# A change to a kernel

A Trainium2 kernel in Tile. Each change is traced through the code before it is run; then its result is given, and at the end why.

## The inputs

From the reference program:

~~~python
D_MODEL = 1024
BATCH = 1
SEQ = 1024
DEPTH = 1
GRID_W = 64
CTX_LEN = 256
N_HEADS = 8
N_KV_HEADS = 2
HEAD_DIM = 64
GQA_GROUP = N_HEADS // N_KV_HEADS
ATT_WIDTH = N_HEADS * HEAD_DIM
KV_WIDTH = N_KV_HEADS * HEAD_DIM
CONV_WIDTH = D_MODEL - ATT_WIDTH
CONV_GROUPS = 8
CONV_K = 3
WINDOW = 128
BLOCK = 128
ROPE_THETA = 10000.0
N_EXPERTS = 16
EC_CAPACITY_FACTOR = 2
D_EXPERT = 1024
EPS = 1e-6
IN_WIDTH = ATT_WIDTH + 2 * KV_WIDTH + 3 * CONV_WIDTH
SPLIT_POINTS = [ATT_WIDTH, ATT_WIDTH + KV_WIDTH, ATT_WIDTH + 2 * KV_WIDTH,
                ATT_WIDTH + 2 * KV_WIDTH + CONV_WIDTH, ATT_WIDTH + 2 * KV_WIDTH + 2 * CONV_WIDTH]
kernel_name = "hybrid_dit_swa_shortconv_ecmoe"
_drawn_inputs = setup_inputs
def setup_inputs(seed: int = 0) -> dict:
    key = jax.random.key(seed)
    ks = jax.random.split(key, 17)
    D = D_MODEL
    nrm = jax.random.normal
    f32 = jnp.float32
    return {
        "x": nrm(ks[0], (BATCH, SEQ, D), f32),
        "c": nrm(ks[1], (BATCH, D), f32),
        "ctx": nrm(ks[2], (BATCH, CTX_LEN, D), f32),
        "c_ctx": nrm(ks[3], (D,), f32),
        "w_ada": nrm(ks[4], (DEPTH, D, 6 * D), f32) * (0.5 * D ** -0.5),
        "b_ada": nrm(ks[5], (DEPTH, 6 * D), f32) * 0.01,
        "g_mix": 1.0 + 0.1 * nrm(ks[6], (DEPTH, D), f32),
        "w_in": nrm(ks[7], (DEPTH, D, IN_WIDTH), f32) * D ** -0.5,
        "conv_w": nrm(ks[8], (DEPTH, CONV_K, CONV_WIDTH), f32) * CONV_K ** -0.5,
        "sink": nrm(ks[9], (DEPTH, N_HEADS), f32),
        "w_out": nrm(ks[10], (DEPTH, D, D), f32) * D ** -0.5,
        "g_ffn": 1.0 + 0.1 * nrm(ks[11], (DEPTH, D), f32),
        "w_router": nrm(ks[12], (DEPTH, D, N_EXPERTS), f32) * D ** -0.5,
        "w_gate": nrm(ks[13], (DEPTH, N_EXPERTS, D, D_EXPERT), f32) * D ** -0.5,
        "w_up": nrm(ks[14], (DEPTH, N_EXPERTS, D, D_EXPERT), f32) * D ** -0.5,
        "w_down": nrm(ks[15], (DEPTH, N_EXPERTS, D_EXPERT, D), f32) * D_EXPERT ** -0.5,
        "g_final": 1.0 + 0.1 * nrm(ks[16], (D,), f32),
    }
def setup_inputs(seed=0):
    import zlib
    import numpy as np
    out = dict(_drawn_inputs(seed))
    spreads = {}
    factors = {'ctx': 3.72, 'b_ada': 4.745, 'sink': 8.0, 'g_ffn': 3.268}
    for name, (base, spread) in spreads.items():
        noise = np.random.default_rng([zlib.crc32(name.encode()), seed]).standard_normal(out[name].shape)
        drawn = base * np.exp(spread * noise) if base else spread * noise
        out[name] = __import__('jax').numpy.asarray(drawn.astype(out[name].dtype))
    for name, factor in factors.items():
        out[name] = (out[name] * factor).astype(out[name].dtype)
    return out
~~~

## The kernel

This version passes the check below. Parts that the changes do not touch are left out, as marked.

~~~python
import math
from contextlib import ExitStack
import numpy as np
import concourse.bass as bass
import concourse.tile as tile
from concourse import mybir
from concourse._compat import with_exitstack
F32 = mybir.dt.float32
F32R = mybir.dt.float32r
BF = mybir.dt.bfloat16
I32 = mybir.dt.int32
AF = mybir.ActivationFunctionType
OP = mybir.AluOpType
AX = mybir.AxisListType
ET = mybir.EngineType
D = 1024
S = 1024
CTX = 256
NH = 8
HD = 64
NE = 16
CAP = 128
EPS = 1e-6
NT = S // 128
KC = D // 128
QW = 512
BG0, CG0, HV0 = 768, 1280, 1792
NEG = -1.0e30
NSLOT = 21
NW4 = 6
class Slots:
    def __init__(self, pool, n):
        self.pool = pool
        self.free_list = list(range(n))
        self.count = 0
        self.names = {}
    def get(self, shape, dtype, name, slot=None):
        assert slot is not None or self.free_list, sorted(self.names.values())
        i = self.free_list.pop(0) if slot is None else slot
        self.count += 1
        self.names[i] = name
        t = self.pool.tile([128, 2048], dtype, tag=f"slot{i}", name=f"{name}_{self.count}")
        return shaped(t, shape), i
    def put(self, *slots):
        for s in slots:
            assert s not in self.free_list
            self.free_list.append(s)
            self.names.pop(s, None)
def shaped(t, shape):
    v = t[:, :math.prod(shape)]
    if len(shape) == 2:
        v = v.rearrange("p (a b) -> p a b", a=shape[0])
    elif len(shape) == 3:
        v = v.rearrange("p (a b c) -> p a b c", a=shape[0], b=shape[1])
    return v
def weave(streams):
    left = [[g, 0.0, total] for g, total in streams]
    while left:
        s = min(left, key=lambda q: q[1] / q[2])
        try:
            s[1] += next(s[0])
        except StopIteration:
            left.remove(s)
@with_exitstack
def tile_layer(ctx, tc, x, c, cx, c_ctx, w_ada, b_ada, g_mix, w_in, conv_w, sink, w_out, g_ffn,
# ... lines 66 to 68 left out
    consts = ctx.enter_context(tc.tile_pool(name="consts", bufs=1))
    big = ctx.enter_context(tc.tile_pool(name="big", bufs=1))
    work = ctx.enter_context(tc.tile_pool(name="work", bufs=1))
    psum = ctx.enter_context(tc.tile_pool(name="psum", bufs=1, space=bass.MemoryType.PSUM))
    dram = ctx.enter_context(tc.tile_pool(name="dram", bufs=1, space=bass.MemoryType.DRAM))
    ctx.enter_context(tc.manual_schedule(engines={ET.PE}))
    slots = Slots(big, NSLOT)
# ... lines 76 to 81 left out
    rows_d = dram.tile([4, D], F32, name="rows_d")
    h2_d = dram.tile([S, D], F32, name="h2_d")
    acc_d = dram.tile([S, D], F32, name="acc_d")
    def w4(name, shape=(1024,), dtype=F32):
        return shaped(work.tile([128, 1026 if dtype != BF else 2052], dtype, tag="w4", bufs=NW4, name=name), shape)
    def p2(i, name):
        return psum.tile([128, 2, 512], F32, tag=f"P{i}", name=name)
    def p1(i, name):
        return psum.tile([128, 512], F32, tag=f"C{i}", name=name)
    flip = [0]
    def p1n(name):
        flip[0] ^= 1
        return p1(flip[0], name)
    mm = nc.tensor.matmul
    ident = consts.tile([128, 128], F32, name="ident")
    nc.sync.dma_start(ident, ident_in)
    small = consts.tile([128, 128], F32, name="small")
    nc.sync.dma_start(small[0:8], c.rearrange("o (k p) -> (o k) p", p=128))
    nc.sync.dma_start(small[8:16], c_ctx.rearrange("(k p) -> k p", p=128))
    nc.sync.dma_start(small[16:32], b_ada[:, 0:2 * D].rearrange("o (k p) -> (o k) p", p=128))
    nc.sync.dma_start(small[32:40], g_mix.rearrange("o (k p) -> (o k) p", p=128))
    nc.sync.dma_start(small[40:52], conv_w.rearrange("o t (f p) -> (o t f) p", p=128))
    def load_pair(src, i, name):
        t, s = slots.get((2, D), F32, name)
        nc.sync.dma_start(t, src.rearrange("o (t p) d -> p (o t) d", p=128)[:, 2 * i:2 * i + 2, :])
        return t, s
    ctx_tiles = load_pair(cx, 0, "cxt")
    wa = []
    for k in range(KC):
        t, s = slots.get((2 * D,), F32, "wa")
        nc.sync.dma_start(t, wada_k[k][:, 0:2 * D])
        wa.append((t, s))
    wkv_r, s_wkvr = slots.get((8, 256), F32, "wkvr")
    nc.sync.dma_start(wkv_r, win_v[:, :, QW:768])
    xp = [load_pair(x, i, "xt") for i in range(2)]
    ssq = consts.tile([128, 16], F32, name="ssq")
    rstd = consts.tile([128, 16], F32, name="rstd")
    ntmp = consts.tile([128, 2, 16], F32, name="ntmp")
    ntmi = consts.tile([128, 16], I32, name="ntmi")
    ones_b = consts.tile([128, 128], BF, name="ones_b")
    ones_f = consts.tile([128, 1], F32, name="ones_f")
    nc.vector.memset(ones_b, 1.0)
    nc.vector.memset(ones_f, 1.0)
    smallT = consts.tile([128, 52], F32, name="smallT")
    ps = p1n("ps_small")
# ... lines 127 to 130 left out
    silu_c = consts.tile([128, 16], F32, name="silu_c")
    nc.scalar.activation(silu_c, smallT[:, 0:16], AF.Silu)
    cst = consts.tile([128, 8, 4], F32R, name="cst")
    for j in range(2):
        sl = silu_c[:, 8 * j:8 * j + 8]
        nc.vector.tensor_copy(cst[:, :, 2 * j], sl)
        nc.vector.tensor_tensor(cst[:, :, 2 * j + 1], sl, cst[:, :, 2 * j].bitcast(F32), op=OP.subtract)
    def rms(t, col, junk):
        nc.scalar.activation(junk, t, AF.Square, accum_out=ssq[:, col:col + 1])
        h, a = [ntmp[:, i, col:col + 1] for i in range(2)]
        y = rstd[:, col:col + 1]
        nc.vector.tensor_scalar(h, ssq[:, col:col + 1], 0.5 / D, 0.5 * EPS, op0=OP.mult, op1=OP.add)
        nc.vector.tensor_scalar(ntmi[:, col:col + 1], h.bitcast(I32), 1, None, op0=OP.logical_shift_right)
        nc.vector.tensor_scalar(y.bitcast(I32), ntmi[:, col:col + 1], -1, 0x5f3759df - 0x400000 - 2 ** 31,
                                op0=OP.mult, op1=OP.add)
        for _ in range(3):
            nc.vector.tensor_scalar(a, y, y, h, op0=OP.mult, op1=OP.mult)
            nc.vector.tensor_scalar(y, a, 1.5, y, op0=OP.subtract, op1=OP.mult)
    def norm_pair(pair, cols):
        for i, col in enumerate(cols):
            t = pair[0][:, i]
            rms(t, col, w4("junk"))
            nc.vector.tensor_scalar(t, t, rstd[:, col:col + 1], None, op0=OP.mult)
    def split(name, src, shape):
        hi, s1 = slots.get(shape, F32R, name + "h")
        lo, s2 = slots.get(shape, F32R, name + "l")
        nc.scalar.copy(hi, src)
        nc.vector.tensor_tensor(lo, src, hi.bitcast(F32), op=OP.subtract)
        return hi, lo, s1, s2
    pm = [p2(0, "pm0"), p2(1, "pm1")]
    for k in range(KC):
        t, s = wa[k]
        hi, lo, s1, s2 = split("wa", t, (2 * D,))
        for w, first, last in ((hi, k == 0, False), (lo, False, k == KC - 1)):
            for n in range(4):
                mm(pm[n // 2][:4, n % 2, :], cst[:, k, :], w[:, n * 512:(n + 1) * 512], start=first, stop=last)
        slots.put(s, s1, s2)
        if k == 2:
            norm_pair(ctx_tiles, [8, 9])
    mrow = slots.get((4, 512), F32, "mrow")
    for n in range(4):
        (nc.scalar.copy if n % 2 else nc.vector.tensor_copy)(mrow[0][:4, n], pm[n // 2][:4, n % 2, :])
    sum4 = consts.tile([128, 2], F32, name="sum4")
    nc.vector.tensor_reduce(sum4[:4, 0:1], ident[:4, 0:2], axis=AX.X, op=OP.add)
    nc.vector.tensor_reduce(sum4[:4, 1:2], ident[:4, 2:4], axis=AX.X, op=OP.add)
    pmT = p1n("pmT")
    pmTv = pmT[:, :32].rearrange("p (j two) -> p j two", two=2)
    mflat = mrow[0].rearrange("p a b -> p (a b)")
    for j in range(16):
        mm(pmTv[:, j, :], mflat[:4, j * 128:(j + 1) * 128], sum4[:4, :], start=True, stop=True)
    slots.put(mrow[1])
    mshift = consts.tile([128, 8, 2], F32, name="mshift")
    mscale = consts.tile([128, 8, 2], F32, name="mscale")
    for j in (1, 0):
        nc.vector.tensor_tensor(mshift[:, :, j], pmTv[:, 0:8, j], smallT[:, 16:24], op=OP.add)
        nc.vector.tensor_tensor(mscale[:, :, j], pmTv[:, 8:16, j], smallT[:, 24:32], op=OP.add)
        nc.vector.scalar_tensor_tensor(mscale[:, :, j], mscale[:, :, j], 1.0, gmixT, op0=OP.add, op1=OP.mult)
    sinkb = consts.tile([128, NH], F32, name="sinkb")
    sink8 = consts.tile([128, NH], F32, name="sink8")
    nc.sync.dma_start(sinkb, sink.partition_broadcast(128).rearrange("p o h -> p (o h)"))
    nc.vector.tensor_scalar(sink8, sinkb, 8.0, None, op0=OP.mult)
    def hT_slots(n, name):
        return [slots.get((4, n), F32R, name + a) for a in ("h", "l", "h", "l")]
    def build_hT(tiles, n, j, hT, k):
        ps = p1n("ps_xt")
        for i, t in enumerate(tiles):
            nc.tensor.transpose(ps[:, i * 128:(i + 1) * 128], t[:, k * 128:(k + 1) * 128], ident)
        hf = w4("hf", (n,))
        hi, lo = hT[2 * (k // 4)][0][:, k % 4], hT[2 * (k // 4) + 1][0][:, k % 4]
        if k % 2:
            nc.scalar.activation(hf, ps[:, :n], AF.Identity, scale=mscale[:, k, j:j + 1], bias=mshift[:, k, j:j + 1])
            nc.vector.tensor_copy(hi, hf)
            nc.vector.tensor_tensor(lo, hf, hi.bitcast(F32), op=OP.subtract)
        else:
            nc.vector.tensor_scalar(hf, ps[:, :n], mscale[:, k, j:j + 1], mshift[:, k, j:j + 1],
                                    op0=OP.mult, op1=OP.add)
            nc.scalar.copy(hi, hf)
            nc.gpsimd.tensor_tensor(lo, hf, hi.bitcast(F32), op=OP.subtract)
    def hl(hT, k, tok):
        g, kk = divmod(k, 4)
        return hT[2 * g][0][:, kk, tok], hT[2 * g + 1][0][:, kk, tok]
    kcv, s_kc = slots.get((1536,), F32R, "kcv")
    KCx = kcv[:, 0:1024].rearrange("p (a b c) -> p a b c", a=2, b=2)
    VCx = kcv[:, 1024:1536].rearrange("p (a b) -> p a b", a=2)
    vx, s_vx = slots.get((8, 256), F32R, "vx")
    def kv_out(ps_k, ps_v, kdst, vdst):
        vd = vdst.rearrange("p (a b c) -> p a b c", a=2, b=2)
        vin = ps_v.rearrange("p (a c) -> p a c", a=2)
        nc.scalar.copy(vd[:, :, 0], vin)
        nc.vector.tensor_tensor(vd[:, :, 1], vin, vd[:, :, 0].bitcast(F32), op=OP.subtract)
        kp = w4("kp", (2, 2, 128), F32R)
        kin = ps_k.rearrange("p (a b) -> p a b", a=2)
        for dup in range(2):
            nc.scalar.copy(kp[:, 0, :, dup * 64:dup * 64 + 64], kin)
        for dup in range(2):
            nc.vector.tensor_tensor(kp[:, 1, :, dup * 64:dup * 64 + 64], kin,
                                    kp[:, 0, :, dup * 64:dup * 64 + 64].bitcast(F32), op=OP.subtract)
        pk = p1(2 + flip[0], "pk")
        for a in range(2):
            for b in range(2):
                nc.tensor.transpose(pk[:, (2 * a + b) * 128:(2 * a + b + 1) * 128], kp[:, a, b].bitcast(F32), ident)
        for hl_ in range(2):
            nc.scalar.copy(kdst[hl_], pk[:, hl_ * 256:(hl_ + 1) * 256].rearrange("p (b c) -> p b c", b=2))
    wkv_h, wkv_l, skv1, skv2 = split("wkv", wkv_r, (8, 256))
    slots.put(s_wkvr)
    def proj_kv(hT, tok, ps, k):
        hi, lo = hl(hT, k, tok)
        mm(ps, hi, wkv_h[:, k], start=k == 0, stop=False)
        mm(ps, hi, wkv_l[:, k], start=False, stop=False)
        mm(ps, lo, wkv_h[:, k], start=False, stop=k == KC - 1)
    def build_and_kv(tiles, j, hT, n):
        banks = [p2(i, "ps_kv") for i in range((n + 1) // 2)]
        acc = [banks[i // 2][:, i % 2, 0:256] for i in range(n)]
        for k in range(KC + 1):
            if k < KC:
                build_hT(tiles, n * 128, j, hT, k)
            if k:
                for i in range(n):
                    proj_kv(hT, slice(i * 128, (i + 1) * 128), acc[i], k - 1)
        return acc
    hcT = hT_slots(256, "hcT")
    acc = build_and_kv([ctx_tiles[0][:, i] for i in range(2)], 1, hcT, 2)
    slots.put(ctx_tiles[1])
    ropet = work.tile([128, NT, 3, 32], F32, tag="early", name="ropet")
    nc.sync.dma_start(ropet, rope)
    for i in range(2):
        kv_out(acc[i][:, 0:128], acc[i][:, 128:256], [KCx[:, a, :, i * 128:(i + 1) * 128] for a in range(2)], VCx[:, i])
    slots.put(*[s for _, s in hcT])
    def rotate(ps, n, t):
        v = ps.rearrange("p (h d) -> p h d", d=HD)
        t1 = w4("t1", (n, HD))
        t2 = w4("t2", (n, HD))
        nc.vector.tensor_tensor(t1.rearrange("p h (a b) -> p (h a) b", a=2),
                                ps.rearrange("p (h d) -> p h d", d=32),
                                ropet[:, t:t + 1, 0, :].to_broadcast([128, 2 * n, 32]), op=OP.mult)
        for j, (a, b) in enumerate(((0, 32), (32, 0))):
            nc.vector.tensor_tensor(t2[:, :, a:a + 32], v[:, :, b:b + 32],
                                    ropet[:, t:t + 1, 1 + j, :].to_broadcast([128, n, 32]), op=OP.mult)
        nc.gpsimd.tensor_tensor(t1, t1, t2, op=OP.add)
        return t1
    KX, s_kx = zip(*[slots.get((2, S), F32R, "kx") for _ in range(2)])
    for i in range(2):
        norm_pair(xp[i], [2 * i, 2 * i + 1])
    hT = []
    def half_kv(half):
        hT.append(hT_slots(512, "hT"))
        acc = build_and_kv([xp[2 * half + i // 2][0][:, i % 2] for i in range(4)], 0, hT[half], 4)
        slots.put(xp[2 * half][1], xp[2 * half + 1][1])
        for i in range(4):
            t = 4 * half + i
            t1 = rotate(acc[i][:, 0:128], 2, t)
            kv_out(t1.rearrange("p a b -> p (a b)"), acc[i][:, 128:256],
                   [KX[a][:, :, t * 128:(t + 1) * 128] for a in range(2)], vx[:, t])
    half_kv(0)
    xp += [load_pair(x, 2 + i, "xt") for i in range(2)]
    for i in range(2):
        norm_pair(xp[2 + i], [4 + 2 * i, 5 + 2 * i])
    half_kv(1)
    slots.put(skv1, skv2)
    maskt = work.tile([128, 768], BF, tag="mp", name="maskt")
    nc.sync.dma_start(maskt, amask)
    wq = []
    for g in range(2):
        r, s_ = slots.get((4, 512), F32, "wqr")
        nc.sync.dma_start(r, win_v[:, 4 * g:4 * g + 4, 0:QW])
        wq.append(split("wq", r, (4, 512)))
        slots.put(s_)
    mod_acc = {}
    def mod_row(r):
        acc = w4("acc")
        for k in range(KC):
            wt = w4("wmod")
            nc.sync.dma_start(wt, wada_k[k][:, (2 + r) * D:(3 + r) * D])
            if k == 0:
                nc.vector.tensor_scalar(acc, wt, silu_c[:, 0:1], None, op0=OP.mult)
            else:
                nc.vector.scalar_tensor_tensor(acc, wt, silu_c[:, k:k + 1], acc, op0=OP.mult, op1=OP.add)
        mod_acc[r] = acc
    def mod_sum(r):
        acc = mod_acc.pop(r)
        brow = w4("brow")
        nc.sync.dma_start(brow[0:1], b_ada[:, (2 + r) * D:(3 + r) * D])
        pr = p2(1, "pr")
        for n in range(2):
            mm(pr[:1, n], ones_f, acc[:, n * 512:(n + 1) * 512], start=True, stop=True)
        nc.vector.tensor_tensor(brow[0:1], pr[:1].rearrange("p a b -> p (a b)"), brow[0:1], op=OP.add)
        nc.sync.dma_start(rows_d[r:r + 1, :], brow[0:1])
    qT = []
    qs_of = {}
    def q_proj(t):
        half, i = divmod(t, 4)
        ps = p1(2 + t % 2, "ps_q")
        for k in range(KC):
            hi, lo = hl(hT[half], k, slice(i * 128, (i + 1) * 128))
            g, kk = divmod(k, 4)
            mm(ps, hi, wq[g][0][:, kk], start=k == 0, stop=False)
            mm(ps, hi, wq[g][1][:, kk], start=False, stop=False)
            mm(ps, lo, wq[g][0][:, kk], start=False, stop=k == KC - 1)
        t1 = rotate(ps, 8, t)
        qs = w4("qs", (8, 2, HD), F32R)
        nc.scalar.copy(qs[:, :, 0, :], t1)
        nc.vector.tensor_tensor(qs[:, :, 1, :], t1, qs[:, :, 0, :].bitcast(F32), op=OP.subtract)
        qs_of[t] = qs
    def q_turn(t):
        if t % 2 == 0:
            qT.append(slots.get((2, 8, 128), F32R, "qT"))
        qs = qs_of.pop(t)
        pq = p2(0, "pq")
        pqf = pq.rearrange("p a b -> p (a b)")
        for h in range(8):
            nc.tensor.transpose(pqf[:, h * 128:(h + 1) * 128],
                                qs[:, h].rearrange("p a b -> p (a b)").bitcast(F32), ident)
        nc.scalar.copy(qT[-1][0][:, t % 2].rearrange("p a b -> p (a b)"), pqf)
    for t in range(NT):
        if t % 2 == 0:
            mod_row(t // 2)
        q_proj(t)
        if t:
            q_turn(t - 1)
        if t in (3, 5, 7):
            mod_sum((t - 3) // 2)
    q_turn(NT - 1)
    for r in wq:
        slots.put(r[2], r[3])
    attT = {}
    negm = consts.tile([128, NT, NH], F32, name="negm")
    mx = consts.tile([128, NT, NH], F32, name="mx")
    esum = consts.tile([128, NT, NH], F32, name="esum")
    rec = consts.tile([128, NT, NH], F32, name="rec")
    prob = {}
    def geometry(b):
        blocks = [t for t in (b - 1, b, b + 1) if 0 <= t < NT]
        return blocks, 128 * (2 + len(blocks))
    def scores(u):
        b, hp = divmod(u, 4)
        kv = hp // 2
# ... lines 367 to 402 left out
    def values(u):
        b, hp = divmod(u, 4)
        kv = hp // 2
# ... lines 406 to 410 left out
        def flush():
            pth, js = pending.pop(0)
            for n, j in enumerate(js):
                vt = (VCx[:, j] if j < 2 else vx[:, blocks[j - 2]])[:, kv * 128:(kv + 1) * 128]
                for a in range(2):
                    mm(po, vt, pth[:, a, n * 256:(n + 1) * 256], start=j == 0 and a == 0, stop=j == nb - 1 and a == 1)
            return 0.22 * len(js)
# ... lines 418 to 438 left out
        up = work.tile([64, 2, 128], F32, tag="up", name="up")
# ... lines 440 to 446 left out
    def attention():
        for u in range(4 * NT + 1):
            if u == 2:
                mod_sum(3)
            gens = ([scores(u)] if u < 4 * NT else []) + ([values(u - 1)] if u else [])
            while gens:
                for g in list(gens):
                    try:
                        yield next(g)
                    except StopIteration:
                        gens.remove(g)
# ... lines 458 to 460 left out
    def conv_load(i):
        if i >= 12:
            return
        f, part = divmod(i, 3)
        raw = w4("wcr", (8, 128))
        c0 = conv_col[part] + f * 128
        nc.sync.dma_start(raw, win_v[:, :, c0:c0 + 128])
        wsp, s_w = slots.get((2, 8, 128), F32R, "wcs")
        nc.scalar.copy(wsp[:, 0], raw)
        nc.gpsimd.tensor_tensor(wsp[:, 1], raw, wsp[:, 0].bitcast(F32), op=OP.subtract)
        conv_w_of[i] = (wsp, s_w)
# ... lines 472 to 512 left out
    for r in hT:
        slots.put(*[s for _, s in r])
    def bcast_row(dst, src):
        nc.sync.dma_start(dst, src.partition_broadcast(128))
    rowsb, s_rows1 = slots.get((2, D), F32, "rowsA")
# ... lines 518 to 533 left out
    triu = consts.tile([128, 128], BF, name="triu")
    nc.sync.dma_start(triu, triu_in)
    iota1 = consts.tile([128, 128], F32, name="iota1")
    nc.sync.dma_start(iota1, iota_in[:, 0:128])
    tokid = consts.tile([128, 1], F32, name="tokid")
    nc.sync.dma_start(tokid, iota_in[:, 128:129])
    wr = consts.tile([128, 8, NE], F32, name="wr")
    nc.sync.dma_start(wr, w_router.rearrange("o (k p) e -> p (o k) e", p=128))
    modT = work.tile([24, 128], F32, tag="sa", name="modT")
    for i, src in enumerate((rows_d[1], rows_d[2], g_ffn[0])):
# ... lines 544 to 546 left out
    b2T = consts.tile([128, KC], F32, name="b2T")
    s2T = consts.tile([128, KC], F32, name="s2T")
# ... lines 549 to 554 left out
    lbias = consts.tile([128, NE], F32, name="lbias")
    nc.vector.tensor_copy(lbias, pbias[:, :NE])
    nc.vector.tensor_tensor(wr, wr, s2T.unsqueeze(2).to_broadcast([128, KC, NE]), op=OP.mult)
    aff = consts.tile([128, NT, 32], F32, name="aff")
    nc.vector.memset(aff, 0.0)
    vals = work.tile([128, NT, NE, 8], BF, tag="early", name="vals")
    nc.vector.memset(vals, 0.0)
    res = consts.tile([128, NE], F32, name="res")
    srt = {}
    L = consts.tile([NE, 2, 128], F32, name="L")
# ... lines 565 to 568 left out
        half, i = divmod(t, 4)
        tok = slice(i * 128, (i + 1) * 128)
        ah, s_ah = slots.get((2, 8, 128), F32R, "ah")
        for k0, src in ((0, attT[half][0][:, :, tok]), (4, cvT[0][0][:, :, t * 128:(t + 1) * 128]),
                        (6, cvT[1][0][:, :, t * 128:(t + 1) * 128])):
# ... lines 574 to 576 left out
        xt = w4("xres")
# ... lines 578 to 595 left out
    def finish_h2(t):
        h2, xt = h2_of.pop(t), x2_of.pop(t)
        nc.vector.scalar_tensor_tensor(h2, xt, rstd[:, t:t + 1], S2, op0=OP.mult, op1=OP.mult)
        nc.gpsimd.tensor_tensor(h2, h2, B2, op=OP.add)
        nc.sync.dma_start(h2_d[t * 128:(t + 1) * 128, :], h2)
    def route(t):
        xt = x2_of[t]
# ... lines 603 to 614 left out
        lgT = work.tile([NE, 128], F32, tag="lgT", name="lgT")
# ... lines 616 to 619 left out
        sc = work.tile([128, 4], F32, tag="sc", bufs=2, name="sc")
# ... lines 621 to 627 left out
    def keep_values(t):
        v, a_t = vals[:, t], aff[:, t, 0:NE]
        nc.gpsimd.memset(v[:, :, 0], float(128 * t))
        nc.vector.tensor_copy(v[:, :, 1], tokid[:, 0:1].to_broadcast([128, NE]))
        nc.vector.tensor_copy(v[:, :, 2], a_t)
        nc.vector.tensor_tensor(res, a_t, v[:, :, 2], op=OP.subtract)
        nc.vector.tensor_copy(v[:, :, 3], res)
        nc.vector.tensor_tensor(v[:, :, 4], res, v[:, :, 3], op=OP.subtract)
    def half_cleaners(cur, other, s):
        while s:
            a, b = [v.rearrange("p (n two s) -> p n two s", two=2, s=s) for v in (cur, other)]
            nc.vector.tensor_tensor(b[:, :, 0], a[:, :, 0], a[:, :, 1], op=OP.max)
            nc.vector.tensor_tensor(b[:, :, 1], a[:, :, 0], a[:, :, 1], op=OP.min)
            cur, other = other, cur
            s //= 2
        return cur
    def sort(t0, n):
        P = 32 * n
        pa = p1(1, "pa")
        nc.tensor.transpose(pa[:P, :128], aff[:, t0:t0 + n, :].rearrange("p a b -> p (a b)"), ident)
        a = work.tile([128, 128], F32, tag="sa", name="sa")
        nc.scalar.mul(a[:P, 0:64], pa[:P, 0:64], -1.0)
        nc.scalar.copy(a[:P, 64:128], pa[:P, 64:128])
        s = work.tile([128, 128], F32, tag="ss", bufs=2, name="ss")
# ... lines 652 to 663 left out
    def merge(t):
        xq = work.tile([NE, 128], F32, tag="xq", name="xq")
# ... lines 666 to 687 left out
    def pump(keep):
        while todo and len(slots.free_list) > keep:
            m, e, kk = todo.pop(0)
            t, s = slots.get((2, D), F32, "raw")
            nc.sync.dma_start(t, wsrc[m][0, e, kk * 256:(kk + 1) * 256, :].rearrange("(k p) f -> p k f", p=128))
            loaded[m, e, kk] = (t, s)
    pump(2)
    def steps(*gens):
        for g in gens:
            yield from g
    def merges(ts):
        for t in ts:
            merge(t)
        return
        yield
# ... lines 703 to 719 left out
        for _ in side:
# ... lines 721 to 730 left out
    thr = consts.tile([NE, 1], F32, name="thr")
# ... lines 732 to 734 left out
    M = consts.tile([128, NT, 2, NE], BF, name="M")
# ... lines 736 to 747 left out
    pos = work.tile([128, NT, 2, NE], F32, tag="mp", name="pos")
    nc.vector.tensor_tensor(pos, pfv, M, op=OP.mult)
    nc.vector.tensor_tensor(pos[:, :, 0, :], pos[:, :, 0, :], pos[:, :, 1, :], op=OP.add)
    idx = consts.tile([128, NE], I32, name="idx")
    gate_w = consts.tile([128, NE], F32, name="gate_w")
    onehot = {}
    def choose_mask(e):
        oh = w4("oh", (1024,), BF).rearrange("p (a b) -> p a b", a=NT)
        if e < 2:
            nc.vector.tensor_tensor(oh, iota1[:, None, :].to_broadcast([128, NT, 128]),
                                    pos[:, :, 0, e].unsqueeze(2).to_broadcast([128, NT, 128]), op=OP.is_equal)
        else:
            for t in range(NT):
                nc.gpsimd.tensor_scalar(oh[:, t], iota1, pos[:, t, 0, e:e + 1], None, op0=OP.is_equal)
        onehot[e] = oh
    def choose(e):
        oh = onehot.pop(e)
        pi = p1(0, "pi")
        for t in range(NT):
            mm(pi[:, 0:8], oh[:, t], vals[:, t, e, :], start=t == 0, stop=t == NT - 1)
        got = work.tile([128, 8], F32, tag="got", bufs=2, name="got")
        nc.vector.tensor_copy(got, pi[:, 0:8])
        nc.vector.tensor_tensor(idx[:, e:e + 1], got[:, 0:1], got[:, 1:2], op=OP.add)
        nc.vector.tensor_tensor(got[:, 2:3], got[:, 2:3], got[:, 3:4], op=OP.add)
        nc.vector.tensor_tensor(gate_w[:, e:e + 1], got[:, 2:3], got[:, 4:5], op=OP.add)
    wpairs = [[slots.free_list.pop(0) for _ in range(2)] for _ in range(3)]
    xslots = [slots.free_list.pop(0) for _ in range(3)]
    def transpose_split(src, name):
        s = xslots.pop(0)
        dst, _ = slots.get((2, 8, 128), F32R, name, slot=s)
        for g in range(2):
            ps = p1(g, name + "p")
            for k in range(4):
                nc.tensor.transpose(ps[:, k * 128:(k + 1) * 128], src[:, (4 * g + k) * 128:(4 * g + k + 1) * 128], ident)
            d = dst[:, 0, 4 * g:4 * g + 4].rearrange("p a b -> p (a b)")
            nc.scalar.copy(d, ps)
            nc.vector.tensor_tensor(dst[:, 1, 4 * g:4 * g + 4].rearrange("p a b -> p (a b)"), ps, d.bitcast(F32),
                                    op=OP.subtract)
        return dst, s
# ... lines 787 to 807 left out
    def gather(e):
        xr = w4("xr")
        nc.gpsimd.indirect_dma_start(out=xr, out_offset=None, in_=h2_d[:, :],
                                     in_offset=bass.IndirectOffsetOnAxis(ap=idx[:, e:e + 1], axis=0))
        xrow[e] = xr
    def turn_x(e):
        st[e] = {"x": transpose_split(xrow.pop(e), "xT")}
    def turn_h(e):
        st[e]["hT"] = transpose_split(st[e].pop("h"), "hTt")
    def gate_part(e):
        pg = p2(0, "pg")
        yield from expert_mm("g", e, st[e]["x"][0], [pg[:, 0], pg[:, 1]])
        h = w4("hid")
        nc.scalar.activation(h, pg.rearrange("p a b -> p (a b)"), AF.Silu)
        st[e]["h"] = h
    def up_part(e):
        xT, s_x = st[e]["x"]
        pu = p2(1, "pu")
        yield from expert_mm("u", e, xT, [pu[:, 0], pu[:, 1]])
        xslots.append(s_x)
        h = st[e]["h"]
        nc.vector.tensor_tensor(h, h, pu.rearrange("p a b -> p (a b)"), op=OP.mult)
    def down_part(e):
        hTt, s_h = st.pop(e)["hT"]
        py = [p1(2 + n, "py") for n in range(2)]
        yield from expert_mm("d", e, hTt, py)
        xslots.append(s_h)
        y = w4("yt")
        for n in range(2):
            cols = slice(n * 512, (n + 1) * 512)
            nc.vector.scalar_tensor_tensor(y[:, cols], py[n], gate_w[:, e:e + 1], GT2[:, cols],
                                           op0=OP.mult, op1=OP.mult)
        nc.gpsimd.indirect_dma_start(out=acc_d[:, :], out_offset=bass.IndirectOffsetOnAxis(ap=idx[:, e:e + 1], axis=0),
                                     in_=y, in_offset=None, compute_op=OP.add)
    def run(gen, at=(), do=()):
        for i, _ in enumerate(gen):
            for a, d in zip(at, do):
                if a == i:
                    d()
# ... lines 847 to 863 left out
        def after():
            if e + 2 < NE:
                choose(e + 2)
                gather(e + 2)
                if e + 3 < NE:
                    choose_mask(e + 3)
# ... lines 870 to 878 left out
        xt, s_x = slots.get((D,), F32, "xfin")
# ... lines 880 to 884 left out
def _constants():
    import ml_dtypes
    t = np.arange(S)
    nf = HD // 4
    inv = (np.float32(10000.0) ** (-np.arange(nf, dtype=np.float32) / np.float32(nf))).astype(np.float32)
    ang = np.concatenate([(t // 64).astype(np.float32)[:, None] * inv, (t % 64).astype(np.float32)[:, None] * inv], -1)
    cs, sn = np.cos(ang).astype(np.float32), np.sin(ang).astype(np.float32)
    tab = np.stack([cs, -sn, sn], 1)
    rope = np.ascontiguousarray(tab.reshape(NT, 128, 3, 32).transpose(1, 0, 2, 3)).astype(np.float32)
    q = np.arange(128)[:, None]
    j = np.arange(128)[None, :]
    amask = np.zeros((128, 768), np.float32)
    amask[:, 256:384] = np.where(j >= q, 0.0, NEG)
    amask[:, 512:640] = np.where(j <= q, 0.0, NEG)
    amask = amask.astype(ml_dtypes.bfloat16)
    ident = np.eye(128, dtype=np.float32)
# ... lines 901 to 904 left out
_INS = ['x', 'c', 'ctx', 'c_ctx', 'w_ada', 'b_ada', 'g_mix', 'w_in', 'conv_w', 'sink', 'w_out', 'g_ffn',
        'w_router', 'w_gate', 'w_up', 'w_down', 'g_final']
_OUTS = [((1, 1024, 1024), 'float32')]
def kernel(**inputs):
# ... lines 909 to 915 left out
    for name, a in given:
        arrays[f"in_{name}_dram"] = a
        args.append(nc.dram_tensor(f"in_{name}_dram", a.shape, _mybir.dt.from_np(a.dtype), kind="ExternalInput").ap())
    for i, (shape, dtype) in enumerate(_OUTS):
        dt = _mybir.dt.from_np(np.dtype(dtype))
        args.append(nc.dram_tensor(f"out_{i}_dram", shape, dt, kind="ExternalOutput").ap())
# ... lines 922 to 927 left out
~~~

## The check

Each version is built for the chip and then run in the instruction-level simulator with its race detector on. The run must end, and the outputs must be finite and agree with the reference within bounds. A version can fail by a data race, a semaphore race, a deadlock, NaN or inf, wrong values, a read of memory that it has not written, or a refusal by the build. The simulator fills memory that was never written with NaN and refuses most reads of bytes that still belong to an earlier tile. Tile gives a tile its slot at its first write; tiles of one tag take their slots in the order in which the code first writes them, while other ready work may be reordered; a deadlock over slots is found when the kernel is built.

## Change 1, to the kernel above

~~~diff
--- before.py
+++ after.py
@@ -89,10 +89,15 @@
     def p1(i, name):
         return psum.tile([128, 512], F32, tag=f"C{i}", name=name)
     flip = [0]
-    def p1n(name):
-        flip[0] ^= 1
+    def p1n(name, n=2):
+        flip[0] = (flip[0] + 1) % n
         return p1(flip[0], name)
     mm = nc.tensor.matmul
+    def load_pair(src, i, name):
+        t, s = slots.get((2, D), F32, name)
+        nc.sync.dma_start(t, src.rearrange("o (t p) d -> p (o t) d", p=128)[:, 2 * i:2 * i + 2, :])
+        return t, s
+    ctx_tiles = load_pair(cx, 0, "cxt")
     ident = consts.tile([128, 128], F32, name="ident")
     nc.sync.dma_start(ident, ident_in)
     small = consts.tile([128, 128], F32, name="small")
@@ -101,11 +106,6 @@
     nc.sync.dma_start(small[16:32], b_ada[:, 0:2 * D].rearrange("o (k p) -> (o k) p", p=128))
     nc.sync.dma_start(small[32:40], g_mix.rearrange("o (k p) -> (o k) p", p=128))
     nc.sync.dma_start(small[40:52], conv_w.rearrange("o t (f p) -> (o t f) p", p=128))
-    def load_pair(src, i, name):
-        t, s = slots.get((2, D), F32, name)
-        nc.sync.dma_start(t, src.rearrange("o (t p) d -> p (o t) d", p=128)[:, 2 * i:2 * i + 2, :])
-        return t, s
-    ctx_tiles = load_pair(cx, 0, "cxt")
     wa = []
     for k in range(KC):
         t, s = slots.get((2 * D,), F32, "wa")
@@ -114,6 +114,8 @@
     wkv_r, s_wkvr = slots.get((8, 256), F32, "wkvr")
     nc.sync.dma_start(wkv_r, win_v[:, :, QW:768])
     xp = [load_pair(x, i, "xt") for i in range(2)]
+    ropet = work.tile([128, NT, 3, 32], F32, tag="early", name="ropet")
+    nc.sync.dma_start(ropet, rope)
     ssq = consts.tile([128, 16], F32, name="ssq")
     rstd = consts.tile([128, 16], F32, name="rstd")
     ntmp = consts.tile([128, 2, 16], F32, name="ntmp")
@@ -146,11 +148,22 @@
         for _ in range(3):
             nc.vector.tensor_scalar(a, y, y, h, op0=OP.mult, op1=OP.mult)
             nc.vector.tensor_scalar(y, a, 1.5, y, op0=OP.subtract, op1=OP.mult)
-    def norm_pair(pair, cols):
-        for i, col in enumerate(cols):
-            t = pair[0][:, i]
-            rms(t, col, w4("junk"))
-            nc.vector.tensor_scalar(t, t, rstd[:, col:col + 1], None, op0=OP.mult)
+    def norm_tiles(pairs, c0):
+        n = 2 * len(pairs)
+        for i in range(n):
+            nc.scalar.activation(w4("junk"), pairs[i // 2][0][:, i % 2], AF.Square, accum_out=ssq[:, c0 + i:c0 + i + 1])
+        h, a, y = ntmp[:, 0, c0:c0 + n], ntmp[:, 1, c0:c0 + n], rstd[:, c0:c0 + n]
+        nc.vector.tensor_scalar(h, ssq[:, c0:c0 + n], 0.5 / D, 0.5 * EPS, op0=OP.mult, op1=OP.add)
+        nc.vector.tensor_scalar(ntmi[:, c0:c0 + n], h.bitcast(I32), 1, None, op0=OP.logical_shift_right)
+        nc.vector.tensor_scalar(y.bitcast(I32), ntmi[:, c0:c0 + n], -1, 0x5f3759df - 0x400000 - 2 ** 31,
+                                op0=OP.mult, op1=OP.add)
+        for _ in range(3):
+            nc.vector.tensor_tensor(a, y, y, op=OP.mult)
+            nc.vector.tensor_tensor(a, a, h, op=OP.mult)
+            nc.vector.scalar_tensor_tensor(y, a, 1.5, y, op0=OP.subtract, op1=OP.mult)
+        for i in range(n):
+            t = pairs[i // 2][0][:, i % 2]
+            nc.vector.tensor_scalar(t, t, rstd[:, c0 + i:c0 + i + 1], None, op0=OP.mult)
     def split(name, src, shape):
         hi, s1 = slots.get(shape, F32R, name + "h")
         lo, s2 = slots.get(shape, F32R, name + "l")
@@ -166,19 +179,21 @@
                 mm(pm[n // 2][:4, n % 2, :], cst[:, k, :], w[:, n * 512:(n + 1) * 512], start=first, stop=last)
         slots.put(s, s1, s2)
         if k == 2:
-            norm_pair(ctx_tiles, [8, 9])
+            norm_tiles([ctx_tiles], 8)
+    norm_tiles(xp, 0)
+    xp += [load_pair(x, 2 + i, "xt") for i in range(2)]
     mrow = slots.get((4, 512), F32, "mrow")
     for n in range(4):
         (nc.scalar.copy if n % 2 else nc.vector.tensor_copy)(mrow[0][:4, n], pm[n // 2][:4, n % 2, :])
-    sum4 = consts.tile([128, 2], F32, name="sum4")
-    nc.vector.tensor_reduce(sum4[:4, 0:1], ident[:4, 0:2], axis=AX.X, op=OP.add)
-    nc.vector.tensor_reduce(sum4[:4, 1:2], ident[:4, 2:4], axis=AX.X, op=OP.add)
     pmT = p1n("pmT")
-    pmTv = pmT[:, :32].rearrange("p (j two) -> p j two", two=2)
     mflat = mrow[0].rearrange("p a b -> p (a b)")
     for j in range(16):
-        mm(pmTv[:, j, :], mflat[:4, j * 128:(j + 1) * 128], sum4[:4, :], start=True, stop=True)
+        nc.tensor.transpose(pmT[:, 4 * j:4 * j + 4], mflat[:4, j * 128:(j + 1) * 128], ident[:4, :4])
     slots.put(mrow[1])
+    mparts = work.tile([128, 16, 2, 2], F32, tag="sa", name="mparts")
+    nc.vector.tensor_copy(mparts.rearrange("p j a b -> p (j a b)"), pmT[:, :64])
+    pmTv = work.tile([128, 16, 2], F32, tag="lgT", name="pmTv")
+    nc.vector.tensor_tensor(pmTv, mparts[:, :, :, 0], mparts[:, :, :, 1], op=OP.add)
     mshift = consts.tile([128, 8, 2], F32, name="mshift")
     mscale = consts.tile([128, 8, 2], F32, name="mscale")
     for j in (1, 0):
@@ -191,8 +206,9 @@
     nc.vector.tensor_scalar(sink8, sinkb, 8.0, None, op0=OP.mult)
     def hT_slots(n, name):
         return [slots.get((4, n), F32R, name + a) for a in ("h", "l", "h", "l")]
-    def build_hT(tiles, n, j, hT, k):
-        ps = p1n("ps_xt")
+    def build_hT(tiles, j, hT, k):
+        n = 128 * len(tiles)
+        ps = p1n("ps_xt", 3)
         for i, t in enumerate(tiles):
             nc.tensor.transpose(ps[:, i * 128:(i + 1) * 128], t[:, k * 128:(k + 1) * 128], ident)
         hf = w4("hf", (n,))
@@ -213,80 +229,80 @@
     KCx = kcv[:, 0:1024].rearrange("p (a b c) -> p a b c", a=2, b=2)
     VCx = kcv[:, 1024:1536].rearrange("p (a b) -> p a b", a=2)
     vx, s_vx = slots.get((8, 256), F32R, "vx")
-    def kv_out(ps_k, ps_v, kdst, vdst):
-        vd = vdst.rearrange("p (a b c) -> p a b c", a=2, b=2)
-        vin = ps_v.rearrange("p (a c) -> p a c", a=2)
-        nc.scalar.copy(vd[:, :, 0], vin)
-        nc.vector.tensor_tensor(vd[:, :, 1], vin, vd[:, :, 0].bitcast(F32), op=OP.subtract)
-        kp = w4("kp", (2, 2, 128), F32R)
-        kin = ps_k.rearrange("p (a b) -> p a b", a=2)
-        for dup in range(2):
-            nc.scalar.copy(kp[:, 0, :, dup * 64:dup * 64 + 64], kin)
-        for dup in range(2):
-            nc.vector.tensor_tensor(kp[:, 1, :, dup * 64:dup * 64 + 64], kin,
-                                    kp[:, 0, :, dup * 64:dup * 64 + 64].bitcast(F32), op=OP.subtract)
-        pk = p1(2 + flip[0], "pk")
-        for a in range(2):
-            for b in range(2):
-                nc.tensor.transpose(pk[:, (2 * a + b) * 128:(2 * a + b + 1) * 128], kp[:, a, b].bitcast(F32), ident)
-        for hl_ in range(2):
-            nc.scalar.copy(kdst[hl_], pk[:, hl_ * 256:(hl_ + 1) * 256].rearrange("p (b c) -> p b c", b=2))
+    KX, s_kx = zip(*[slots.get((2, S), F32R, "kx") for _ in range(2)])
     wkv_h, wkv_l, skv1, skv2 = split("wkv", wkv_r, (8, 256))
     slots.put(s_wkvr)
-    def proj_kv(hT, tok, ps, k):
-        hi, lo = hl(hT, k, tok)
-        mm(ps, hi, wkv_h[:, k], start=k == 0, stop=False)
-        mm(ps, hi, wkv_l[:, k], start=False, stop=False)
-        mm(ps, lo, wkv_h[:, k], start=False, stop=k == KC - 1)
-    def build_and_kv(tiles, j, hT, n):
-        banks = [p2(i, "ps_kv") for i in range((n + 1) // 2)]
-        acc = [banks[i // 2][:, i % 2, 0:256] for i in range(n)]
-        for k in range(KC + 1):
-            if k < KC:
-                build_hT(tiles, n * 128, j, hT, k)
-            if k:
-                for i in range(n):
-                    proj_kv(hT, slice(i * 128, (i + 1) * 128), acc[i], k - 1)
-        return acc
+    def proj_kv(hT, banks, k):
+        for i in range(2 * len(banks)):
+            hi, lo = hl(hT, k, slice(i * 128, (i + 1) * 128))
+            ps = banks[i // 2][:, (i % 2) * 256:(i % 2) * 256 + 256]
+            mm(ps, hi, wkv_h[:, k], start=k == 0 and i % 2 == 0, stop=False, skip_group_check=True)
+            mm(ps, hi, wkv_l[:, k], start=False, stop=False, skip_group_check=True)
+            mm(ps, lo, wkv_h[:, k], start=False, stop=k == KC - 1 and i % 2 == 1, skip_group_check=True)
+    def rotary(v, out1, t0, nt, n):
+        t2 = w4("t2", (nt * n * HD,))
+        for i in range(nt):
+            m = slice(i * n * HD, (i + 1) * n * HD)
+            tab = ropet[:, t0 + i:t0 + i + 1]
+            nc.vector.tensor_tensor(out1[:, m].rearrange("p (h d) -> p h d", d=32), v[i].rearrange("p (h d) -> p h d", d=32),
+                                    tab[:, :, 0].to_broadcast([128, 2 * n, 32]), op=OP.mult)
+            nc.vector.tensor_tensor(t2[:, m].rearrange("p (h d) -> p h d", d=HD), v[i].rearrange("p (h d) -> p h d", d=HD),
+                                    tab[:, 0, 1:3].rearrange("p a b -> p (a b)").unsqueeze(1).to_broadcast([128, n, HD]),
+                                    op=OP.mult)
+        o, t = [q.rearrange("p (h d) -> p h d", d=HD) for q in (out1, t2)]
+        nc.gpsimd.tensor_tensor(o[:, :, 0:32], o[:, :, 0:32], t[:, :, 32:64], op=OP.add)
+        nc.gpsimd.tensor_tensor(o[:, :, 32:64], o[:, :, 32:64], t[:, :, 0:32], op=OP.add)
+    def kv_post(bank, vdst, t0):
+        v2 = bank.rearrange("p (t c) -> p t c", t=2)
+        for i in range(2):
+            vin = v2[:, i, 128:256].rearrange("p (a c) -> p a c", a=2)
+            vd = vdst[:, i].rearrange("p (a b c) -> p a b c", a=2, b=2)
+            nc.scalar.copy(vd[:, :, 0], vin)
+            nc.vector.tensor_tensor(vd[:, :, 1], vin, vd[:, :, 0].bitcast(F32), op=OP.subtract)
+        k1 = w4("k1", (256,))
+        if t0 is None:
+            nc.vector.tensor_copy(k1.rearrange("p (t c) -> p t c", t=2), v2[:, :, 0:128])
+        else:
+            rotary([v2[:, i, 0:128] for i in range(2)], k1, t0, 2, 2)
+        kp = w4("kp", (2, 4, 128), F32R)
+        kin = k1.rearrange("p (a b) -> p a b", a=4)[:, :, None, :].to_broadcast([128, 4, 2, HD])
+        hi, lo = [kp[:, a].rearrange("p a (b c) -> p a b c", b=2) for a in range(2)]
+        nc.scalar.copy(hi, kin)
+        nc.vector.tensor_tensor(lo, kin, hi.bitcast(F32), op=OP.subtract)
+        return kp
+    def kv_turn(kp, kdst):
+        for a in range(2):
+            pk = p1n("pk", 3)
+            for kv in range(2):
+                for i in range(2):
+                    nc.tensor.transpose(pk[:, (2 * kv + i) * 128:(2 * kv + i + 1) * 128],
+                                        kp[:, a, 2 * i + kv].bitcast(F32), ident)
+            nc.scalar.copy(kdst[a], pk.rearrange("p (b c) -> p b c", b=2))
+    def turn_later(half, kps):
+        for i, kp in enumerate(kps):
+            t = 4 * half + 2 * i
+            kv_turn(kp, [KX[a][:, :, t * 128:(t + 2) * 128] for a in range(2)])
+    LAG = 2
     hcT = hT_slots(256, "hcT")
-    acc = build_and_kv([ctx_tiles[0][:, i] for i in range(2)], 1, hcT, 2)
-    slots.put(ctx_tiles[1])
-    ropet = work.tile([128, NT, 3, 32], F32, tag="early", name="ropet")
-    nc.sync.dma_start(ropet, rope)
-    for i in range(2):
-        kv_out(acc[i][:, 0:128], acc[i][:, 128:256], [KCx[:, a, :, i * 128:(i + 1) * 128] for a in range(2)], VCx[:, i])
-    slots.put(*[s for _, s in hcT])
-    def rotate(ps, n, t):
-        v = ps.rearrange("p (h d) -> p h d", d=HD)
-        t1 = w4("t1", (n, HD))
-        t2 = w4("t2", (n, HD))
-        nc.vector.tensor_tensor(t1.rearrange("p h (a b) -> p (h a) b", a=2),
-                                ps.rearrange("p (h d) -> p h d", d=32),
-                                ropet[:, t:t + 1, 0, :].to_broadcast([128, 2 * n, 32]), op=OP.mult)
-        for j, (a, b) in enumerate(((0, 32), (32, 0))):
-            nc.vector.tensor_tensor(t2[:, :, a:a + 32], v[:, :, b:b + 32],
-                                    ropet[:, t:t + 1, 1 + j, :].to_broadcast([128, n, 32]), op=OP.mult)
-        nc.gpsimd.tensor_tensor(t1, t1, t2, op=OP.add)
-        return t1
-    KX, s_kx = zip(*[slots.get((2, S), F32R, "kx") for _ in range(2)])
-    for i in range(2):
-        norm_pair(xp[i], [2 * i, 2 * i + 1])
-    hT = []
-    def half_kv(half):
-        hT.append(hT_slots(512, "hT"))
-        acc = build_and_kv([xp[2 * half + i // 2][0][:, i % 2] for i in range(4)], 0, hT[half], 4)
-        slots.put(xp[2 * half][1], xp[2 * half + 1][1])
-        for i in range(4):
-            t = 4 * half + i
-            t1 = rotate(acc[i][:, 0:128], 2, t)
-            kv_out(t1.rearrange("p a b -> p (a b)"), acc[i][:, 128:256],
-                   [KX[a][:, :, t * 128:(t + 1) * 128] for a in range(2)], vx[:, t])
-    half_kv(0)
-    xp += [load_pair(x, 2 + i, "xt") for i in range(2)]
-    for i in range(2):
-        norm_pair(xp[2 + i], [4 + 2 * i, 5 + 2 * i])
-    half_kv(1)
-    slots.put(skv1, skv2)
+    hT = [hT_slots(512, "hT")]
+    cbank = p1(3, "ps_ckv")
+    bank0 = p2(0, "ps_kv0")
+    todo_b = [([ctx_tiles[0][:, i] for i in range(2)], 1, hcT, k) for k in range(KC)]
+    todo_b += [([xp[i // 2][0][:, i % 2] for i in range(4)], 0, hT[0], k) for k in range(KC)]
+    todo_k = [(hcT, [cbank], k) for k in range(KC)] + [(hT[0], [bank0[:, 0], bank0[:, 1]], k) for k in range(KC)]
+    for i in range(2 * KC + LAG):
+        if i < 2 * KC:
+            build_hT(*todo_b[i])
+        if i >= LAG:
+            proj_kv(*todo_k[i - LAG])
+        if i == KC + LAG:
+            slots.put(ctx_tiles[1], *[s for _, s in hcT])
+            kpc = kv_post(cbank, VCx, None)
+        if i == KC + LAG + 3:
+            kv_turn(kpc, [KCx[:, a] for a in range(2)])
+    slots.put(xp[0][1], xp[1][1])
+    norm_tiles(xp[2:], 4)
+    kps0 = [kv_post(bank0[:, i], vx[:, 2 * i:2 * i + 2], 2 * i) for i in range(2)]
     maskt = work.tile([128, 768], BF, tag="mp", name="maskt")
     nc.sync.dma_start(maskt, amask)
     wq = []
@@ -319,36 +335,63 @@
     qs_of = {}
     def q_proj(t):
         half, i = divmod(t, 4)
-        ps = p1(2 + t % 2, "ps_q")
+        ps = p1(3, "ps_q")
         for k in range(KC):
             hi, lo = hl(hT[half], k, slice(i * 128, (i + 1) * 128))
             g, kk = divmod(k, 4)
             mm(ps, hi, wq[g][0][:, kk], start=k == 0, stop=False)
             mm(ps, hi, wq[g][1][:, kk], start=False, stop=False)
             mm(ps, lo, wq[g][0][:, kk], start=False, stop=k == KC - 1)
-        t1 = rotate(ps, 8, t)
+            yield 0.65
+        t1 = w4("t1", (512,))
+        rotary([ps], t1, t, 1, 8)
         qs = w4("qs", (8, 2, HD), F32R)
-        nc.scalar.copy(qs[:, :, 0, :], t1)
-        nc.vector.tensor_tensor(qs[:, :, 1, :], t1, qs[:, :, 0, :].bitcast(F32), op=OP.subtract)
+        tv = t1.rearrange("p (h d) -> p h d", d=HD)
+        nc.scalar.copy(qs[:, :, 0, :], tv)
+        nc.vector.tensor_tensor(qs[:, :, 1, :], tv, qs[:, :, 0, :].bitcast(F32), op=OP.subtract)
         qs_of[t] = qs
     def q_turn(t):
         if t % 2 == 0:
             qT.append(slots.get((2, 8, 128), F32R, "qT"))
         qs = qs_of.pop(t)
-        pq = p2(0, "pq")
-        pqf = pq.rearrange("p a b -> p (a b)")
-        for h in range(8):
-            nc.tensor.transpose(pqf[:, h * 128:(h + 1) * 128],
-                                qs[:, h].rearrange("p a b -> p (a b)").bitcast(F32), ident)
-        nc.scalar.copy(qT[-1][0][:, t % 2].rearrange("p a b -> p (a b)"), pqf)
-    for t in range(NT):
-        if t % 2 == 0:
-            mod_row(t // 2)
-        q_proj(t)
-        if t:
-            q_turn(t - 1)
-        if t in (3, 5, 7):
-            mod_sum((t - 3) // 2)
+        for g in range(2):
+            pq = p1n("pq", 3)
+            for h in range(4):
+                nc.tensor.transpose(pq[:, h * 128:(h + 1) * 128],
+                                    qs[:, 4 * g + h].rearrange("p a b -> p (a b)").bitcast(F32), ident)
+            nc.scalar.copy(qT[-1][0][:, t % 2, 4 * g:4 * g + 4].rearrange("p a b -> p (a b)"), pq)
+    def q_stream(ts):
+        for t in ts:
+            if t % 2 == 0:
+                mod_row(t // 2)
+            for i, c in enumerate(q_proj(t)):
+                yield c
+                if t and i == 5:
+                    q_turn(t - 1)
+                    yield 0.9
+            if t in (3, 5, 7):
+                mod_sum((t - 3) // 2)
+    hT.append(hT_slots(512, "hT"))
+    bank1 = p2(1, "ps_kv1")
+    def second_half():
+        for k in range(KC + LAG):
+            if k < KC:
+                build_hT([xp[2 + i // 2][0][:, i % 2] for i in range(4)], 0, hT[1], k)
+                yield 0.45
+            if k == KC:
+                slots.put(xp[2][1], xp[3][1])
+            if k == 4:
+                turn_later(0, kps0)
+                yield 0.9
+            if k >= LAG:
+                proj_kv(hT[1], [bank1[:, 0], bank1[:, 1]], k - LAG)
+                yield 1.3
+    weave([(second_half(), 15.0), (q_stream(range(4)), 24.5)])
+    slots.put(skv1, skv2)
+    kps1 = [kv_post(bank1[:, i], vx[:, 4 + 2 * i:6 + 2 * i], 4 + 2 * i) for i in range(2)]
+    weave([(q_stream(range(4, 6)), 1.0)])
+    turn_later(1, kps1)
+    weave([(q_stream(range(6, 8)), 1.0)])
     q_turn(NT - 1)
     for r in wq:
         slots.put(r[2], r[3])
@@ -889,7 +932,7 @@
     inv = (np.float32(10000.0) ** (-np.arange(nf, dtype=np.float32) / np.float32(nf))).astype(np.float32)
     ang = np.concatenate([(t // 64).astype(np.float32)[:, None] * inv, (t % 64).astype(np.float32)[:, None] * inv], -1)
     cs, sn = np.cos(ang).astype(np.float32), np.sin(ang).astype(np.float32)
-    tab = np.stack([cs, -sn, sn], 1)
+    tab = np.stack([cs, sn, -sn], 1)
     rope = np.ascontiguousarray(tab.reshape(NT, 128, 3, 32).transpose(1, 0, 2, 3)).astype(np.float32)
     q = np.arange(128)[:, None]
     j = np.arange(128)[None, :]
~~~

### Trace

1. Hunks in order.
 - `p1n` takes `n` and cycles tags C0..C(n-1).
 - `load_pair` and `ctx_tiles` move up; slot 0 still goes to `cxt`.
 - `ropet` (tag `early`) is loaded earlier.
 - `norm_pair` becomes `norm_tiles`, batched over columns of `ssq`, `ntmp`, `rstd`.
 - The second x pairs load before `mrow`. The `sum4` matmuls become transposes into `pmT`, then `mparts` (tag `sa`) and `pmTv` (tag `lgT`).
 - `build_hT` uses three C banks. `kv_out`, `rotate` and `half_kv` become `rotary`, `kv_post`, `kv_turn`, `turn_later`. `cbank` is C3, `bank0` is P0 and `bank1` is P1.
 - `q_proj` becomes a generator on C3. `q_turn` uses C0..C2. `second_half` and `q_stream` are woven.
 - The rope table order changes to cos, sin, -sin.

2. `p1n`. `p1n("ps_small")` and `p1n("pmT")` keep n=2. With n=3, `flip` walks 0, 1, 2, and C3 is separate. PSUM is P0 and P1 (two banks each) plus C0..C3 (four), eight in all, as before.

3. `norm_tiles`. y starts as the shifted-bit guess. Each trip computes a = y·y, a = a·h, y = (a−1.5)·y. The old form was (a−1.5)·y with a = y·y·h, so this is the same recurrence, and the same sign flip occurs per trip from the same negative start. Columns are 8..9, 0..3 and 4..7, which do not overlap. The operands are SBUF fp32 slices. `rms` is still defined for later callers.

4. Modulation. Columns of `cst` are hi/lo for j=0, then hi/lo for j=1. The transpose of `mflat[:4, ...]` gives [128, 4] at columns 4j..4j+3. `mparts[:, :, :, 0] + mparts[:, :, :, 1]` adds hi and lo for each j. `mparts` is [128, 64] values, fully written before it is read. The values agree with the old `sum4` product.

5. Rope. `t2` columns 0:32 get v_lo·sin, and columns 32:64 get v_hi·(−sin). Then `o[0:32] += t[32:64]` gives lo·cos − hi·sin, and `o[32:64] += t[0:32]` gives hi·cos + lo·sin. This matches the old result. GpSimd sees only SBUF here, so the PSUM ban is respected.

6. Shared bank in `proj_kv`: does the second tile lose or inherit bits? Tile i=0 at k=0 sends `start=True`. By the Trainium skill's PSUM page this clears `has_written` over the whole 2 KiB bank on the quadrants written. Tile i=1 then starts with `start=False` in disjoint columns 256..511, finds clear bits and overwrites. No later start touches that bank, so both sums survive.

7. Layout of `kp`. `k1` is (t, kv, 64), so index `2 * i + kv` selects token block i and head kv. `pk` is ordered kv, then i. `kdst[a]` is [128, 2, 256], matching `KCx[:, a]` and `KX[a][:, :, t*128:(t+2)*128]`. The duplication through `[128, 4, 2, HD]` fills 128 columns per head.

8. `slots` count.
 - After the wa loop: cxt, wkvr, xp0 and xp1, so 4.
 - Plus xp2 and xp3: 6. `mrow` comes and goes.
 - kcv, vx and two kx: 10. The wkv split less wkvr: 11. hcT: 15. hT[0]: 19.
 - i=10 frees five: 14. The last hcT projection is at i=9, so this is safe. xp0 and xp1 then go: 12.
 - Both wq halves: 16, with a peak of 17. hT[1]: 20. `q_turn(0)` takes the 21st.
 - `q_turn(2)` needs xp2/xp3 back. It resumes at key 21.3/24.5 = 0.869. `second_half` reaches k=8 at key 12.3/15 = 0.82 and so frees them first. The assertion holds.

9. Weave end. `q_stream(range(4))` has summed 4·5.2 + 3·0.9 = 23.5 at its last yield, key 0.959. `second_half` goes 13.6/15 = 0.907, then 14.9/15 = 0.993. All `bank1` matmuls are therefore issued before `q_stream` resumes. That resumption forms t1, t2 and qs for t=3, then executes `if t in (3, 5, 7): mod_sum((t - 3) // 2)`, which is `mod_sum(0)`.

10. P1 tag. `bank1 = p2(1, "ps_kv1")` and `pr = p2(1, "pr")` share tag P1 in a pool with `bufs=1`. Who still reads `bank1` when `pr` is first written? The readers are in `kps1 = [kv_post(bank1[:, i], ...)]`, traced after the weave and so after `mod_sum(0)`. The `pr` matmul on PE must wait for the release of `bank1`, hence for both `kv_post` calls. That could still complete if those calls, which use only scalar, vector and gpsimd, can run while PE is stopped. The w4 tag decides it.

11. w4 occupancy with PE stopped at the first `mm(pr[:1, n], ones_f, acc...)`. The engine PE is in `manual_schedule`, so its later work stays behind this matmul.
 - `acc` of row 0: read by that matmul. Held.
 - `acc` of row 1: made by `mod_row(1)` at t=2, read by `mod_sum(1)` at t=5. Held.
 - `qs` of t=3: read by `q_turn(3)` transposes at t=4, i=5, behind `pr` on PE. Held.
 - `brow`: first written by its DMA before any `kv_post` tile, then read by the add that needs `pr`. Held.

 Four of `NW4 = 6` are held; hf, wmod, t1 and the t=3 t2 are finished.

12. First `kv_post(bank1[:, 0])`: `k1` is the fifth and `t2` the sixth. After the gpsimd adds `t2` is released and `kp` takes its place, giving six. `k1` is released after the lo subtraction. `kp` stays, because its reader is `turn_later(1, kps1)`, on PE behind `pr`. Five are held.

13. Second `kv_post(bank1[:, 1])`: the new `k1` is the sixth. In `rotary` the next write, `t2[:, m]`, needs a seventh tile. The new `k1` is not finished, since the gpsimd adds need `t2`. Row-0 `acc` and `brow` wait on `pr`; row-1 `acc`, `qs` and `kp` wait on PE work behind `pr`. `pr` waits on `bank1`, whose remaining reader is this same `rotary` (the `t2` product reads `v[i]`). The cycle closes: pr → bank1 release → t2 → w4 slot → pr.

14. Can reordering escape it? `brow` could give back its place only by being written later, but tiles of one tag are first written in code order and `brow` precedes `k1`. Moving `q_turn(3)` ahead of `pr` is barred by the fixed PE order. Giving `pr` different banks is impossible, as P1 has one buffer.

15. Remaining calls. `mod_sum(1)` at t=5 and later follow all reads of `bank1`. In t=4, `mod_row(2)` would hold acc1, acc2, qs3, kp2, kp3 and wmod, exactly six, which fits. `bank0` is read by `kps0` before any new P0 tile. The kps0 phase holds at most kp0, kp1, acc0, t1 and t2, five.

16. Weighing: arithmetic, layouts, accumulation bits and the 21 slots hold on the printed lines. The one fault is `mod_sum(0)` taking P1 before `kv_post(bank1)` is traced, together with six w4 buffers where the path needs seven. It does not depend on timing, so the forecast is a slot deadlock, most likely found at build.

Verdict before the run: it deadlocks (chance of passing: 5 in 100).

### Result

The version deadlocked.

~~~text
DeadlockException: Deadlock detected!
Tile vals_4085 (needed by I-4086, InstMemset from kernel.py::604) is waiting for a slot of tag 'early' of pool 'work' (bufs=1); all of that tag's slots are held by ropet_106.
Tile wor_113_4031 (needed by I-4032, InstDMACopy from kernel.py::573) is waiting for a slot of tag 'slot18' of pool 'big' (bufs=1); all of that tag's slots are held by kcv_32_309.
Tile wor_119_4045 (needed by I-4046, InstDMACopy from kernel.py::573) is waiting for a slot of tag 'slot15' of pool 'big' (bufs=1); all of that tag's slots are held by hTh_44_323.
Tile raw_122_4090 (needed by I-4091, InstDMACopy from kernel.py::735) is waiting for a slot of tag 'slot10' of pool 'big' (bufs=1); all of that tag's slots are held by hTl_53_689.
Tile raw_123_4092 (needed by I-4093, InstDMACopy from kernel.py::735) is waiting for a slot of tag 'slot11' of pool 'big' (bufs=1); all of that tag's slots are held by hTh_54_690.
Tile raw_124_4094 (needed by I-4095, InstDMACopy from kernel.py::735) is waiting for a slot of tag 'slot4' of pool 'big' (bufs=1); all of that tag's slots are held by hTl_55_691.
Tile wor_116_4038 (needed by I-4039, InstDMACopy from kernel.py::573) is waiting for a slot of tag 'slot20' of pool 'big' (bufs=1); all of that tag's slots are held by kx_35_312.
Tile pr_1111 (needed by I-1112, InstMatmult from kernel.py::331) is waiting for a slot of tag 'P1' of pool 'psum' (bufs=1); all of that tag's slots are held by ps_kv1_692.
Tile t2_1136 (needed by I-1138, InstTensorTensor from kernel.py::249) is waiting for a slot of tag 'w4' of pool 'work' (bufs=6); all of that tag's slots are held by acc_702, acc_904, brow_1109, k1_1135, kp_1128, qs_1106.
If the tiles on a line above must be live at the same time, raise bufs= for their tag or give some of them another tag.
  line 965, in kernel: with _tile.TileContext(nc, schedule_with_timeline_sim=True) as tc:
~~~

## Trying a fix

Step 13 found this cycle: `pr_1111` waits for P1 under `ps_kv1_692`, while `t2_1136` lacks a w4 slot behind `acc_702`, `acc_904`, `brow_1109`, `k1_1135`, `kp_1128` and `qs_1106`. `mod_sum(0)` must follow both `bank1` readers but precede `mod_row(2)`, whose tiles need its places.

~~~diff
--- before.py
+++ after.py
@@ -370,5 +370,5 @@
                     q_turn(t - 1)
                     yield 0.9
-            if t in (3, 5, 7):
+            if t in (5, 7):
                 mod_sum((t - 3) // 2)
     hT.append(hT_slots(512, "hT"))
@@ -390,4 +390,5 @@
     slots.put(skv1, skv2)
     kps1 = [kv_post(bank1[:, i], vx[:, 4 + 2 * i:6 + 2 * i], 4 + 2 * i) for i in range(2)]
+    mod_sum(0)
     weave([(q_stream(range(4, 6)), 1.0)])
     turn_later(1, kps1)
~~~

The second `kv_post` now has two `acc`, `qs`, `kp`, `k1` and `t2`: six, and `t2` yields to the second `kp`. Then `brow` replaces `k1`, `bank1` is free and `pr` runs. In t=4, one `acc`, `qs`, two `kp`, `wmod` and the new `acc` make six; t=5 also peaks at six. These tight counts and left-out later stages are the remaining risk, but no cycle remains in the printed path, so a pass is likely. Chance of passing: 84 in 100.

The patched version passed the check.

The pass confirms that tracing `mod_sum(0)` after `kps1` cures the fault for the check; it was not run on a chip. It gives up row 0's sum ahead of the `bank1` reads. "must follow both `bank1` readers but precede `mod_row(2)`" is too strong: on the printed lines `pr` for row 0 could stay at t=3 on P0, whose `bank0` `kps0` already reads, and no run shows that `mod_row(2)` sets a limit.

## Why change 1 failed

The deciding rule comes from the message and the stated check: tiles of one tag are first written in code order, and a tile waits while all slots of its tag are held. In the earlier kernel `mod_sum` also used P1, but both `half_kv` calls, with every read of the KV banks, were traced first.

On a chip. The build stops while the instructions are being ordered, so no program exists and nothing reaches a chip.

The trace in hindsight. Steps 9 to 13 decided it. Recounting gives 23.5/24.5 = 0.959 against 14.9/15 = 0.993, so the last `bank1` matmuls are traced before `mod_sum(0)`; `kps1` follows only after the weave has run both streams to their end.

Step 3 is false in a detail, "The operands are SBUF fp32 slices": `ntmi` is an I32 tile, and `h` and `y` are bitcast to I32 for the first guess. That is harmless, since the old code did the same.

In step 14, "Giving `pr` different banks is impossible" holds only for the code as written, where `pr` has the tag P1. An edit could name P0, another tag of the same shape, as `kps0` is traced before the weave.

Step 15 is false in "holds at most kp0, kp1, acc0, t1 and t2, five": it omits `hf`. The `hf` of k=3 is traced before that `t1` (second half at 4.4/15 = 0.293 against 5.2/24.5 = 0.212) and `turn_later(0, kps0)` comes later still, so six can be live. That is harmless, since `hf` is released without further PE work.

The pass of the patched version settles the doubts about the shared KV bank, the rope order and the 21 slots, as far as the simulator checks them.

To carry over. When a change moves a call, by weaving or otherwise, check whether all slots of a tag that it writes can still be held by tiles whose readers are traced later, and count the shared buffers those readers need while the engine that waits is stopped.
